# A change to a kernel

A Trainium2 kernel in Tile. Each change is traced through the code before it is run; then its result is given, and at the end why.

## The inputs

From the reference program:

~~~python
D_MODEL = 1024
BATCH = 1
SEQ = 2048
DEPTH = 1
DEC_BATCH = 8
DEC_SEQ = 16
PAST_LEN = 2048
CHUNK = 64
N_META = 16
A_HEADS = 8
A_HEAD_DIM = 64
A_WIDTH = A_HEADS * A_HEAD_DIM
A_DECAY_LORA = 64
A_AAA_LORA = 64
A_GATE_LORA = 128
A_COLS = 3 * A_WIDTH + A_DECAY_LORA + A_AAA_LORA + A_GATE_LORA
B_HEADS = 4
B_HEAD_DIM = 128
B_WIDTH = B_HEADS * B_HEAD_DIM
B_CONV = 4
B_COLS = 4 * B_WIDTH + 2 * B_HEADS
D_MIX = A_WIDTH + B_WIDTH
D_IN = A_COLS + B_COLS
D_FF = 2816
FFN_CONV = 3
RMS_EPS = 1e-6
GN_EPS = 64e-5
kernel_name = "hymba_rwkv7_mlstm_convffn_stream_step"
_first_inputs = setup_inputs
_narrow_inputs = setup_inputs
~~~

The reference program's inputs, by name, type and shape:

~~~text
x_prompt: float32 [1, 2048, 1024]
x_sample: float32 [8, 16, 1024]
state_rwkv_shift: float32 [1, 8, 1792]
state_rwkv_wkv: float32 [1, 8, 8, 64, 64]
state_mlstm_conv: float32 [1, 8, 3, 1024]
state_mlstm_C: float32 [1, 8, 4, 128, 128]
state_mlstm_n: float32 [1, 8, 4, 128]
state_mlstm_m: float32 [1, 8, 4]
state_ffn_conv: float32 [1, 8, 2, 2816]
meta_tokens: float32 [16, 1024]
norm_mix: float32 [1, 1024]
w_in: float32 [1, 1024, 3848]
a_mu: float32 [1, 1792]
a_w0: float32 [1, 512]
a_w2: float32 [1, 64, 512]
a_a0: float32 [1, 512]
a_a2: float32 [1, 64, 512]
a_g2: float32 [1, 128, 512]
a_k_k: float32 [1, 512]
a_k_a: float32 [1, 512]
a_r_k: float32 [1, 512]
a_ln_w: float32 [1, 512]
a_ln_b: float32 [1, 512]
b_conv_w: float32 [1, 4, 1024]
b_conv_b: float32 [1, 1024]
b_i_bias: float32 [1, 4]
b_f_bias: float32 [1, 4]
b_hn_w: float32 [1, 512]
w_out: float32 [1, 1024, 1024]
norm_ffn: float32 [1, 1024]
w_up: float32 [1, 1024, 5632]
ffn_conv_w: float32 [1, 3, 2816]
ffn_conv_b: float32 [1, 2816]
w_down: float32 [1, 2816, 1024]
norm_final: float32 [1024]
~~~

## The kernel

This version passes the check below. Parts that the changes do not touch are left out, as marked.

~~~python
import math
from contextlib import ExitStack
import numpy as np
import concourse.bass as bass
import concourse.tile as tile
from concourse import mybir
from concourse._compat import with_exitstack
F32 = mybir.dt.float32
F32R = mybir.dt.float32r
AF = mybir.ActivationFunctionType
ALU = mybir.AluOpType
PSUM = bass.MemoryType.PSUM
DRAM = bass.MemoryType.DRAM
D = 1024
KD = D // 128
NS, LS = 8, 16
NSAMP = NS * LS
NMETA = 16
SEQ = 2048
NT = NSAMP + NMETA + SEQ
PAD = 48
N0 = 272
NW = 384
SEGS = [(0, N0)] + [(N0 + i * NW, NW) for i in range(5)]
GROUPS = [[0, 1], [2, 3], [4, 5]]
FF = 2816
NFF = FF // 128
CHUNKS = [(0, 5), (5, 10), (10, 14), (14, 18), (18, 22)]
EPS = 1e-6
GN_EPS = 64e-5
NEG = -1.0e30
DK = 128 ** -0.5
CDEC = -0.5 * math.exp(-0.5)
def staggered(segs, lag):
    return [(t - i * lag, g) for t in range(KD + lag * (len(segs) - 1)) for i, g in enumerate(segs) if 0 <= t - i * lag < KD]
PAR = {}
_o = 0
# ... lines 38 to 41 left out
NPAR = _o
CT_R, CT_K, CT_V, CT_WA, CT_G, CT_Q2, CT_K2, CT_V2, CT_O2, CT_GATE = 0, 4, 8, 12, 13, 14, 18, 22, 26, 30
def consts():
    c = {}
    p = np.arange(128)
    s, t = p % 64, np.arange(64)
    c["ident"] = np.eye(128)
    c["id64"] = (s[:, None] == t[None]).astype(float)
    st, inc = (s[:, None] < t[None]), (s[:, None] <= t[None])
    blk = (s[:, None] // 16 == t[None] // 16)
    c["msk"] = np.concatenate([st, inc, st & blk, inc & blk], 1)
    lev = []
    for l in (4, 5):
        m = 1 << l
        lev.append((s[:, None] // (2 * m) == t[None] // (2 * m)) & ((s[:, None] // m) % 2 == 0) & ((t[None] // m) % 2 == 1))
    c["lev"] = np.concatenate(lev, 1)
    j = np.arange(128)
    ok = p[:, None] <= j[None]
    oks = ok & (p[:, None] // 16 == j[None] // 16)
    c["mm"] = np.concatenate([np.where(ok, 0.0, NEG), np.where(oks, 0.0, NEG)], 1)
    c["seq8"] = (p[:, None] // 16 == np.arange(8)[None])
    c["seq4"] = (s[:, None] // 16 == np.arange(4)[None])
    c["blk"] = (p[:, None] // 64 == j[None] // 64)
    c["one"] = np.ones((128, 1))
    c["id16"] = np.broadcast_to(np.eye(16).reshape(1, 256), (128, 256))
    off, o = {}, 0
    arrs = []
    for k, v in c.items():
        v = np.ascontiguousarray(v, dtype=np.float32)
        off[k] = (o, v.shape[1])
        o += v.shape[1]
        arrs.append(v)
    return np.concatenate(arrs, 1), off
CONST, COFF = consts()
@with_exitstack
def trunk_kernel(ctx: ExitStack, tc: tile.TileContext, A):
    nc = tc.nc
    V, S, G, T = nc.vector, nc.scalar, nc.gpsimd, nc.tensor
    cp = ctx.enter_context(tc.tile_pool(name="cp", bufs=1))
    dr = ctx.enter_context(tc.tile_pool(name="dr", bufs=1, space=DRAM))
    wp = ctx.enter_context(tc.tile_pool(name="wp", bufs=1))
    big = ctx.enter_context(tc.tile_pool(name="big", bufs=4))
    cst = cp.tile([128, CONST.shape[1]], F32, name="cst")
    par = cp.tile([128, NPAR], F32, name="par")
    late = []
    def C(n, rows=128):
        o, w = COFF[n]
        return cst[:rows, o:o + w]
    def PR(n, i, w=1):
        o = PAR[n][0]
        return par[:, o + i:o + i + w]
    mhalf = cp.tile([128, 8], F32, name="mhalf")
    V.memset(mhalf, -0.5)
    ident, id64, blk, one = C("ident"), C("id64"), C("blk"), C("one")
    def derived(n, w, op):
        t = cp.tile([128, w], F32, name="d_" + n)
        late.append(lambda: op(t))
        return t
    def half(n):
        w = PAR[n][1]
        return derived(n, w, lambda t: V.tensor_scalar(t, PR(n, 0, w), 0.5, None, op0=ALU.mult))
# ... lines 103 to 106 left out
    yd = [dr.tile([128, KD, n], F32, name=f"yd{s}") for s, (_, n) in enumerate(SEGS)]
    def f32(ap):
        return ap.bitcast(F32)
    def mmd(out, lhsT, rhs, start=True, stop=True):
        for h in (0, 64):
            T.matmul(out[h:h + 64], lhsT[h:h + 64], rhs[h:h + 64], start=start, stop=stop)
    def gemm(ps, pairs):
        n = len(pairs)
        for i, (wh, wl, xh, xl) in enumerate(pairs):
            T.matmul(ps, wh, xh, start=(i == 0), stop=False)
            T.matmul(ps, wh, xl, start=False, stop=False)
            T.matmul(ps, wl, xh, start=False, stop=(i == n - 1))
    def tok_tiles(n):
        return [(o, min(128, n - o)) for o in range(0, n, 128)]
    def rs_bcast(ps, ss, rs, n):
        G.tensor_scalar(rs, ss, 1.0 / D, EPS, op0=ALU.mult, op1=ALU.add)
        G.tensor_tensor(rs, rs, mhalf[:, :3], op=ALU.pow)
        for i, (o, r) in enumerate(tok_tiles(n)):
            T.matmul(ps[:, o:o + r], rs[:r, i:i + 1].to_broadcast([r, 128]), ident[:r, :r], start=True, stop=True)
    def split_acts(name, n, src=None, scale=None, raws=None):
        hi, lo = (big.tile([128, KD, NW], F32R, name=name + x, tag="big") for x in ("hi", "lo"))
        for k0 in range(0, KD, 2):
            raw = raws[k0 // 2] if raws else wp.tile([128, 2, NW], F32, name="xraw", tag="xraw", bufs=2)
            if src is not None:
                nc.sync.dma_start(raw[:, :, :n], src[:, k0:k0 + 2])
            if scale is not None:
                for j in range(2):
                    scale(raw[:, j, :n], k0 + j)
            S.copy(hi[:, k0:k0 + 2, :n], raw[:, :, :n])
            V.tensor_tensor(lo[:, k0:k0 + 2, :n], raw[:, :, :n], f32(hi[:, k0:k0 + 2, :n]), op=ALU.subtract)
        return hi, lo
    def load_w(src, cache=None):
        nk = src.shape[1]
        w = wp.tile([128, 2, KD, 128], F32R, name="w", tag="w", bufs=3)
        hi, lo = w[:, 0], w[:, 1]
        if cache in WC:
            nc.gpsimd.dma_start(w, WC[cache][:])
            return hi, lo
        raw = wp.tile([128, KD, 128], F32, name="wraw", tag="wraw", bufs=2)
        nc.sync.dma_start(raw[:, :nk], src)
        S.copy(hi[:, :nk], raw[:, :nk])
        V.tensor_tensor(lo[:, :nk], raw[:, :nk], f32(hi[:, :nk]), op=ALU.subtract)
        if cache is not None:
            WC[cache] = dr.tile([128, 2, KD, 128], F32R, name=f"wc{cache}")
            nc.scalar.dma_start(f32(WC[cache][:]), f32(w))
        return hi, lo
    WC = {}
    with ExitStack() as p1:
        pool = lambda n, b, **k: p1.enter_context(tc.tile_pool(name=n, bufs=b, **k))
        kp = pool("kp", 1)
        ep = pool("ep", 1)
        sp = pool("sp", 2)
        stp = pool("stp", 2)
        ps = pool("ps", 1, space=PSUM)
        def pt(tag, shape=(128, 512), bufs=None):
            b = {"gm": 2, "a": 1, "m": 2, "iv": 1, "ch": 2}[tag]
            return ps.tile(list(shape), F32, name="ps_" + tag, tag=tag, bufs=b)
        raws = [ep.tile([128, 2, NW], F32, name=t, tag=t, bufs=2) for t in ("kb", "ar", "kb", "ar")]
        for i, raw in enumerate(raws):
            (nc.sync, nc.scalar)[i % 2].dma_start(raw[:, :, :N0], A["xT"][:, 2 * i:2 * i + 2, :N0])
        nc.scalar.dma_start(par, A["par"])
        nc.sync.dma_start(cst, A["cst"])
        for op in late:
            op()
        lw2 = kp.tile([128, 2, 512], F32, name="lw2")
        nc.sync.dma_start(lw2, A["lora"])
        shs = kp.tile([128, 14, 8], F32, name="shs")
        nc.sync.dma_start(shs, A["st_shift"])
        cvs = kp.tile([128, 8, 8, 3], F32, name="cvs")
        nc.sync.dma_start(cvs, A["st_conv"])
        ns0 = kp.tile([128, 4, 8], F32, name="ns0")
        nc.sync.dma_start(ns0, A["st_n"])
        gb = kp.tile([4, 10], F32, name="gb")
        nc.sync.dma_start(gb, A["gb"])
        so_sh = kp.tile([128, 14, 9], F32, name="so_sh")
        so_cv = kp.tile([128, 8, 9, 3], F32, name="so_cv")
        so_m = kp.tile([4, 9], F32, name="so_m")
        h_sh = kp.tile([128, 14], F32, name="h_sh")
        h_cv = kp.tile([128, 8, 3], F32, name="h_cv")
        mp = kp.tile([4, 1], F32, name="mp")
        V.memset(mp, 0.0)
        s0 = [big.tile([128, KD * NW], F32, name=f"s0{i}", tag="big") for i in range(2)]
        cns2 = [t[:, 0:1056].rearrange("p (q e) -> p q e", e=132) for t in s0]
        zs2 = [t[:, 1056:1568].rearrange("p (q d) -> p q d", d=64) for t in s0]
        uv = s0[0][:, 1568:2080].rearrange("p (a q d) -> p a q d", a=2, d=64)
        sz2 = [t[:, 2080:2336].rearrange("p (i t) -> p i t", i=2) for t in s0]
        cq = s0[0][:, 2336:2464]
        qn = s0[0][:, 2464:2592]
        ve = s0[1][:, 2336:2336 + 516].rearrange("p (q e) -> p q e", e=129)
        zrow = kp.tile([4, 1], F32, name="zrow")
        V.memset(zrow, 0.0)
        stk = kp.tile([128, NW], F32, name="stk")
        V.memset(stk, 0.0)
        Z = []
        CN = []
        for u in range(4):
            z = stp.tile([128, 64], F32, name=f"z{u}")
            V.memset(z, 0.0)
            Z.append(z)
            cn = stp.tile([128, 132], F32, name=f"cn{u}")
            V.memset(cn, 0.0)
            CN.append(cn)
        def build_h0():
            n = SEGS[0][1]
            acc = et("gg")
            for k in range(KD):
                q = et(("rm", "km", "vm")[k % 3]) if k else acc
                S.activation(q[:, :n], raws[k // 2][:, k % 2, :n], AF.Square)
                if k:
                    V.tensor_tensor(acc[:, :n], acc[:, :n], q[:, :n], op=ALU.add)
            ss = sp.tile([128, 3], F32, name="ss")
            rs = sp.tile([128, 3], F32, name="rs")
# ... lines 219 to 226 left out
            return split_acts("h", n, None, lambda r, k: V.scalar_tensor_tensor(
                r, r, PR("nm", k), rb[:, :n], op0=ALU.mult, op1=ALU.mult), raws)
        def build_h(s):
            c0, n = SEGS[s]
            tt = tok_tiles(n)
            ss = sp.tile([128, 3], F32, name="ss")
            rs = sp.tile([128, 3], F32, name="rs")
            if n % 128:
                G.memset(ss, 1.0)
            for i, (o, r) in enumerate(tt):
                xt = wp.tile([128, D], F32, name="xt", tag="wraw", bufs=2)
                nc.sync.dma_start(xt[:r], A["x"][c0 + o:c0 + o + r])
                S.activation(xt[:r], xt[:r], AF.Square, accum_out=ss[:r, i:i + 1])
            rb = pt("m")
            rs_bcast(rb, ss, rs, n)
            return split_acts("h", n, A["xT"][:, :, c0:c0 + n], lambda r, k: V.scalar_tensor_tensor(
                r, r, PR("nm", k), rb[:, :n], op0=ALU.mult, op1=ALU.mult))
        def proj(w, h, s):
            n = SEGS[s][1]
            p = pt("gm")
            gemm(p[:, :n], [(w[0][:, k], w[1][:, k], h[0][:, k, :n], h[1][:, k, :n]) for k in range(KD)])
            return p
        def et(tag, w=NW, bufs=2):
            return ep.tile([128, w], F32, name=tag, tag=tag, bufs=bufs)
        def mcols(s):
            return 320 if s == 0 else NW
        def shifted(w, h, s, ct, out):
            n = SEGS[s][1]
            p = proj(w, h, s)
            pb = et("pb", 388, 2)
            last = s == len(SEGS) - 1
            parts = []
# ... lines 259 to 274 left out
            for cur, prev, o in parts:
                S.activation(o, cur, AF.Copy, scale=mu1[:, ct:ct + 1])
                V.scalar_tensor_tensor(o, prev, PR("mu", ct), o, op0=ALU.mult, op1=ALU.add)
        def eparts(s):
            return [(0, 8, 16, 0), (128, 3, 64, 136)] if s == 0 else [(0, 6, 64, 0)]
        def gates(w, h, s):
            n, m = SEGS[s][1], mcols(s)
            p = proj(w, h, s)
            li, lf, b, ga, gB = (et(t, NW, 1)[0:4] for t in ("th", "ta", "cs", "bf", "sq"))
            ng = ep.tile([4, NW], F32, name="g_ng", tag="g_ng", bufs=2)
            blks = [(0, 8, 16), (128, 3, 64)] if s == 0 else [(0, 3, 128)]
            if s == 0:
                cols = [((0, 128), (0, 128)), ((128, N0), (176, 320))]
                V.memset(li[:, 128:176], NEG)
            else:
                cols = [((0, n), (0, n))]
            for (a0, a1), (b0, b1) in cols:
                S.activation(li[:, b0:b1], p[0:4, a0:a1], AF.Identity, bias=gb[:, 0:1])
                S.activation(lf[:, b0:b1], p[32:36, a0:a1], AF.Identity, bias=gb[:, 1:2])
# ... lines 294 to 297 left out
            if s == 0:
                V.memset(lf[:, 128:176], 0.0)
            chunks = [(o + i * bl, bl) for o, nb, bl in blks for i in range(nb)]
            for o, bl in chunks:
                V.tensor_tensor_scan(b[:, o:o + bl], one[0:4].to_broadcast([4, bl]), lf[:, o:o + bl], 0.0, op0=ALU.mult, op1=ALU.add)
            V.tensor_tensor(stk[0:4, :m], li[:, :m], b[:, :m], op=ALU.subtract)
            g = stk[0:4]
            for o, bl in chunks:
                V.tensor_tensor_scan(ga[:, o:o + bl], zrow.to_broadcast([4, bl]), g[:, o:o + bl], NEG, op0=ALU.add, op1=ALU.max)
            decs = sp.tile([4, 11], F32, name="decs")
            m0t = sp.tile([4, 4], F32, name="m0t")
            di = 0
            for o, nb, bl in blks:
                w3 = lambda t: t[:, o:o + nb * bl].rearrange("p (b t) -> p b t", t=bl)
                end = lambda t: w3(t)[:, :, bl - 1]
                if nb == 8:
                    m0 = gb[:, 2:10]
                    V.tensor_tensor(so_m[:, 0:8], m0, end(ga), op=ALU.max)
                    V.tensor_tensor(so_m[:, 0:8], so_m[:, 0:8], end(b), op=ALU.add)
                else:
# ... lines 318 to 321 left out
                    if s == len(SEGS) - 1:
                        V.tensor_copy(so_m[:, 8:9], m0t[:, 3:4])
                m0b = m0.unsqueeze(2).to_broadcast([4, nb, bl])
                V.tensor_tensor(w3(ga), w3(ga), m0b, op=ALU.max)
                gl = end(ga)
                V.tensor_tensor(decs[:, di:di + nb], m0, gl, op=ALU.subtract)
                V.tensor_tensor(w3(gB), w3(g), gl.unsqueeze(2).to_broadcast([4, nb, bl]), op=ALU.subtract)
                S.activation(w3(stk[32:36]), w3(gB), AF.Exp)
                V.tensor_tensor(w3(gB), m0b, w3(ga), op=ALU.subtract)
# ... lines 331 to 336 left out
            tm = ep.tile([128, 4, 4, 4], F32, name="g_tm", tag="g_tm", bufs=2)
            for i, (o, L, _) in enumerate(mchunks(s)):
# ... lines 339 to 341 left out
                else:
                    T.matmul(q[:L, :128], stk[:, o:o + L], ident, start=True, stop=True)
                q4 = q[:L, :128].rearrange("p (k e) -> p k e", e=32)[:, :, 0:4]
                S.copy(tm[:L, i], q4)
                V.tensor_scalar(tm[:L, i, 1], tm[:L, i, 1], DK, None, op0=ALU.mult)
            q = pt("m")
            dec = ep.tile([128, 4, 11], F32, name="g_dec", tag="g_dec", bufs=2)
            for hh in range(4):
                T.matmul(q[:, hh * 16:hh * 16 + di], ident[0:4, hh:hh + 1].to_broadcast([4, 128]), decs[:, :di], start=True, stop=True)
            S.copy(dec[:, :, :di], q[:, :64].rearrange("p (h e) -> p h e", e=16)[:, :, :di])
            return ng, tm, dec
        def mchunks(s):
            return [(0, 128, 1), (128, 64, 0), (192, 64, 0), (256, 64, 0)] if s == 0 else [(i * 128, 128, 0) for i in range(3)]
        def store_y(u, s, y):
            n = SEGS[s][1]
            if s == 0:
                nc.sync.dma_start(yd[s][:, u, 0:128], y[:, 0:128])
                nc.sync.dma_start(yd[s][:, u, 128:N0], y[:, 176:320])
            else:
                nc.sync.dma_start(yd[s][:, u], y[:, :n])
        def rwkv(u, s, ws, h, lo1, lo2):
            m = mcols(s)
            rm, km, vm = et("rm"), et("km"), et("vm")
            for w, ct, o in ((ws[1], CT_K + u, km), (ws[0], CT_R + u, rm), (ws[2], CT_V + u, vm)):
                shifted(w, h, s, ct, o)
            us = slice(u * 128, (u + 1) * 128)
            pw = pt("gm")
            T.matmul(pw[:, :m], lw2[0:64, 0, us], lo1[0:64, :m], start=True, stop=True)
            th = et("th", NW, 1)
            S.activation(th[:, :m], pw[:, :m], AF.Tanh, bias=w0h[:, u:u + 1], scale=0.5)
            pa = pt("gm")
            T.matmul(pa[:, :m], lw2[64:128, 0, us], lo1[64:128, :m], start=True, stop=True)
            ta = et("ta", NW, 1)
            S.activation(ta[:, :m], pa[:, :m], AF.Tanh, bias=a0h[:, u:u + 1], scale=0.5)
            pg = pt("gm")
            T.matmul(pg[:, :m], lw2[:, 1, us], lo2[:, :m], start=True, stop=True)
            gg = et("gg")
            S.copy(gg[:, :m], pg[:, :m])
            parts = eparts(s)
            def ev(t, p, a):
                o, nb, bl, eo = p
                return t[:, eo:eo + nb * (bl + 1)].rearrange("p (b t) -> p b t", t=bl + 1)[:, :, a:a + bl]
            def cv(t, p):
                o, nb, bl, eo = p
                return t[:, o:o + nb * bl].rearrange("p (b t) -> p b t", t=bl)
            V.tensor_scalar(th[:, :m], th[:, :m], CDEC, CDEC, op0=ALU.mult, op1=ALU.add)
            cs = et("cs", NW, 1)
            e1 = et("e1", 392, 2)
            for p in parts:
                o, nb, bl, eo = p
                G.memset(e1[:, eo:eo + nb * (bl + 1)].rearrange("p (b t) -> p b t", t=bl + 1)[:, :, 0:1], 1.0)
                for i in range(nb):
                    w = slice(o + i * bl, o + (i + 1) * bl)
                    V.tensor_tensor_scan(cs[:, w], one.to_broadcast([128, bl]), th[:, w], 0.0, op0=ALU.mult, op1=ALU.add)
                S.activation(ev(e1, p, 1), cv(cs, p), AF.Exp)
            S.activation(cs[:, :m], cs[:, :m], AF.Exp, scale=-1.0)
            pls = sp.tile([128, 11], F32, name="pls", tag="pls", bufs=3)
            if s == 0:
                G.tensor_copy(pls[:, 0:8].unsqueeze(2), e1[:, :136].rearrange("p (b t) -> p b t", t=17)[:, :, 16:17])
            pn, eo = (3, 136) if s == 0 else (6, 0)
            G.tensor_copy(pls[:, 11 - pn:].unsqueeze(2), e1[:, eo:eo + pn * 65].rearrange("p (b t) -> p b t", t=65)[:, :, 64:65])
            kf, bf = ta, et("bf", NW, 1)
            V.tensor_scalar(bf[:, :m], ta[:, :m], kk2[:, u:u + 1], kk2[:, u:u + 1], op0=ALU.mult, op1=ALU.add)
            V.tensor_scalar(kf[:, :m], ta[:, :m], ka2[:, u:u + 1], ka1[:, u:u + 1], op0=ALU.mult, op1=ALU.add)
            sq = et("sq", NW, 1)
            S.activation(sq[:, :m], km[:, :m], AF.Square, scale=PR("k_k", u))
            kb = ep.tile([128, 2, NW], F32, name="kb", tag="kb", bufs=2)
            ar = ep.tile([128, 2, NW], F32, name="ar", tag="ar", bufs=2)
            kE = cs
            G.tensor_tensor(kE[:, :m], km[:, :m], cs[:, :m], op=ALU.mult)
            for p in parts:
                V.scalar_tensor_tensor(cv(ar[:, 0], p), cv(km, p), PR("k_k", u), ev(e1, p, 0), op0=ALU.mult, op1=ALU.mult)
                G.tensor_tensor(cv(ar[:, 1], p), cv(rm, p), ev(e1, p, 1), op=ALU.mult)
            V.tensor_tensor(kb[:, 0, :m], kE[:, :m], bf[:, :m], op=ALU.mult)
            V.tensor_tensor(kb[:, 1, :m], kE[:, :m], kf[:, :m], op=ALU.mult)
            G.tensor_tensor(kf[:, :m], km[:, :m], kf[:, :m], op=ALU.mult)
            V.scalar_tensor_tensor(rm[:, :m], rm[:, :m], PR("r_k", u), kf[:, :m], op0=ALU.mult, op1=ALU.mult)
# ... lines 419 to 423 left out
            r2 = sp.tile([128, 6], F32, name="r2")
            V.tensor_scalar(r2[:, :nch], pq[:, :nch], 1e-12, None, op0=ALU.add)
            V.reciprocal(r2[:, :nch], r2[:, :nch])
            if s == 0:
# ... lines 428 to 430 left out
                for q in range(8):
                    mmd(psz[:, :, q * 16:(q + 1) * 16], zs[:, q], ar[:, :, q * 16:(q + 1) * 16])
                S.copy(sz, psz)
            cgroups = [[0, 1], [2, 3], [4]] if s == 0 else [[0, 1], [2, 3], [4, 5]]
            ad = dr.tile([6, 128, 16], F32, name=f"ad{u}_{s}")
            cm = sp.tile([128, 6, 16], F32, name="cm", tag="cm", bufs=1)
            SC, SG = {}, {}
            for cg in cgroups:
                smp = s == 0 and cg[0] == 0
                k = len(cg)
                psS = pt("a", (128, 2, 2, 128))
                for i, c in enumerate(cg):
                    for X in range(2):
                        mmd(psS[:, i, X], kb[:, X, cl(c)], ar[:, :, cl(c)])
                mk = C("msk")[:, 128:256] if smp else C("msk")[:, 0:128]
                sc = sp.tile([128, 2, 448], F32, name="scs", tag="scs", bufs=6)
                for i, c in enumerate(cg):
                    V.scalar_tensor_tensor(sc[:, i, 0:128], psS[:, i, 0], r2[:, c:c + 1], mk, op0=ALU.mult, op1=ALU.mult)
                dg = sp.tile([128, 2, 4, 16], F32, name="dg", tag="dg", bufs=1)
                V.tensor_tensor(dg[:, :k], sc[:, :k, 0:64].rearrange("p c (b j) -> p c b j", j=16),
                                C("seq4").unsqueeze(1).unsqueeze(3).to_broadcast([128, k, 4, 16]), op=ALU.mult)
                V.tensor_reduce(cm[:, cg[0]:cg[0] + k], dg[:, :k].rearrange("p c b j -> p c j b"), axis=mybir.AxisListType.X, op=ALU.add)
                V.tensor_tensor(sc[:, :k, 320:448], psS[:, :k, 1], mk.unsqueeze(1).to_broadcast([128, k, 128]), op=ALU.mult)
                psT = pt("a", (128, 3, 128))
                gc = slice(cg[0] * 64, (cg[-1] + 1) * 64)
                for j, src in enumerate((kb[:, 0, gc], kb[:, 1, gc], vm[:, gc])):
                    if k == 2:
                        T.transpose(psT[:, j], src, ident)
                    else:
                        T.matmul(psT[:64, j], src, ident, start=True, stop=True)
                for i, c in enumerate(cg):
                    for q in range(2):
                        S.copy(sc[q * 64:q * 64 + 64, i, 128:320].rearrange("p (j d) -> p j d", d=64), psT[i * 64:i * 64 + 64, :, q * 64:q * 64 + 64])
                V.tensor_tensor(sc[:, :k, 128:192], sc[:, :k, 128:192], r2[:, cg[0]:cg[0] + k].unsqueeze(2).to_broadcast([128, k, 64]), op=ALU.mult)
                SG[cg[0]] = sc
                for i, c in enumerate(cg):
                    SC[c] = sc[:, i]
            pb = pt("a")
            T.matmul(pb[:, :m], blk, rm[:, :m], start=True, stop=True)
            bo = et("bo")
            V.tensor_tensor(bo[:, :m], pb[:, :m], vm[:, :m], op=ALU.mult)
            nb = 8 * nch
            bt = sp.tile([48, 16, 16], F32, name="bt", tag="bt", bufs=1)
            nc.sync.dma_start(ad[:nch].rearrange("c p j -> p c j"), cm[:, :nch])
            nc.sync.dma_start(bt[:nb].rearrange("q i j -> q (i j)"), ad[:nch].rearrange("c (g i) j -> (c g) (i j)", i=16))
            tb = sp.tile([48, 2, 16, 16], F32, name="tb", tag="tb", bufs=1)
            tmp = sp.tile([48, 64], F32, name="ttmp", tag="ttmp", bufs=1)
            G.tensor_copy(tb[:nb, 0], C("id16")[:nb].rearrange("p (i j) -> p i j", j=16))
            for j in range(15):
                x, y = 15 - j, j + 1
                tv = tmp[:nb, :x * y].rearrange("p (x y) -> p x y", y=y)
                G.tensor_tensor(tv, bt[:nb, j, j + 1:].unsqueeze(2).to_broadcast([nb, x, y]),
                                tb[:nb, 0, j, :y].unsqueeze(1).to_broadcast([nb, x, y]), op=ALU.mult)
                G.tensor_tensor(tb[:nb, 0, j + 1:, :y], tb[:nb, 0, j + 1:, :y], tv, op=ALU.subtract)
            G.tensor_copy(tb[:nb, 1], tb[:nb, 0].rearrange("p i j -> p j i"))
            td = dr.tile([2, nb, 256], F32, name=f"td{u}_{s}")
            nc.sync.dma_start(td[:].rearrange("a q e -> q a e"), tb[:nb].rearrange("p a i j -> p a (i j)"))
            ct = sp.tile([128, 2 * nch, 16], F32, name="ct", tag="ct", bufs=1)
            nc.sync.dma_start(ct, td[:].rearrange("a (c g) (i j) -> (g i) (a c) j", g=8, j=16))
            TAg = []
            for cg in cgroups:
                TA = sp.tile([128, 2, 2, 64], F32, name="TA", tag="TA", bufs=6)
                TAg.append(TA)
                k, c0 = len(cg), cg[0]
                for a in range(2):
                    G.tensor_tensor(TA[:, a, :k].rearrange("p c (b j) -> p c b j", j=16),
                                    ct[:, a * nch + c0:a * nch + c0 + k].unsqueeze(2).to_broadcast([128, k, 4, 16]),
                                    C("seq4").unsqueeze(1).unsqueeze(3).to_broadcast([128, k, 4, 16]), op=ALU.mult)
            def chain():
                st = sp.tile([128, 6, 6], F32, name="bst")
                mv = sp.tile([128, 6, 2], F32, name="bmv")
                yn = et("yn", NW, 2)
                def levels(cg, TA):
                    k, c0 = len(cg), cg[0]
                    if s > 0 or c0 > 0:
                        cL = sp.tile([128, 2, 2, 64], F32, name="cL", tag="cL", bufs=2)
                        lev = C("lev").rearrange("p (l t) -> p l t", t=64)
                        for i, c in enumerate(cg):
                            V.tensor_tensor(cL[:, :, i], SC[c][:, 0:64].unsqueeze(1).to_broadcast([128, 2, 64]), lev, op=ALU.mult)
                        for l in range(2):
                            pi = pt("iv", (128, 2, 2, 64))
                            for i, c in enumerate(cg):
                                mmd(pi[:, 0, i], cL[:, l, i], TA[:, 0, i])
                            wv = sp.tile([128, 2, 64], F32, name="wv", tag="wv")
                            S.copy(wv[:, :k], pi[:, 0, :k])
                            pj = pt("iv", (128, 2, 2, 64))
                            for i, c in enumerate(cg):
                                mmd(pj[:, 0, i], TA[:, 1, i], wv[:, i])
                                if l == 0:
                                    mmd(pj[:, 1, i], wv[:, i], TA[:, 1, i])
                            V.tensor_tensor(TA[:, :2 - l, :k], TA[:, :2 - l, :k], pj[:, :2 - l, :k], op=ALU.subtract)
                    pp = pt("iv", (128, 2, 128))
                    for i, c in enumerate(cg):
                        mmd(pp[:, i], TA[:, 0, i], SC[c][:, 64:192])
                    S.activation(SG[c0][:, :k, 64:192], pp[:, :k], AF.Copy, scale=-1.0)
                for gi, cg in enumerate(cgroups):
                    levels(cg, TAg[gi])
                    smp = s == 0 and cg[0] == 0
                    for i, c in enumerate(cg):
# ... lines 530 to 534 left out
                        else:
                            mmd(pw[:, :64], ar[:, 0, cl(c)], Z[u], start=False, stop=True)
                        wt = sp.tile([128, 64], F32, name="wt", tag="wt")
                        S.copy(wt, pw[:, :64])
# ... lines 539 to 545 left out
                        else:
# ... lines 547 to 550 left out
                            zf = sp.tile([128, 64], F32, name="zf", tag="zf")
                            S.activation(zf, Z[u], AF.Copy, scale=pl)
                            zn = stp.tile([128, 64], F32, name=f"z{u}")
# ... lines 554 to 573 left out
            def post(st, mv, yn):
                rs = sp.tile([128, 6], F32, name="brs")
# ... lines 576 to 595 left out
        def conv4(w, h, s, j, out):
# ... lines 597 to 615 left out
            m = mcols(s)
            ac = et("th", NW, 1)
            for view, o in parts:
                av = ac[:, :128].rearrange("p (s t) -> p s t", t=16) if (s == 0 and len(view(0).shape) == 3) else (ac[:, 128:320] if s == 0 else ac[:, :n])
                V.tensor_scalar(av, view(3), cwh[:, 24 + j:25 + j], cbh[:, j:j + 1], op0=ALU.mult, op1=ALU.add)
                for i in (2, 1, 0):
                    V.scalar_tensor_tensor(av, view(i), cwh[:, i * 8 + j:i * 8 + j + 1], av, op0=ALU.mult, op1=ALU.add)
            t = et("ta", NW, 1)
            S.activation(t[:, :m], ac[:, :m], AF.Tanh)
            V.scalar_tensor_tensor(out[:, :m], t[:, :m], 1.0, ac[:, :m], op0=ALU.add, op1=ALU.mult)
        def mlstm(hd, s, ws, h, gt):
            ng, tm, dec = gt
            n, m = SEGS[s][1], mcols(s)
            qs, ks, vs = et("rm"), et("km"), et("vm")
            conv4(ws[0], h, s, hd, qs)
            conv4(ws[1], h, s, 4 + hd, ks)
            cols = [((0, 128), (0, 128)), ((128, N0), (176, 320))] if s == 0 else [((0, n), (0, n))]
            p = proj(ws[2], h, s)
            og = et("og", NW, 1)
            if s == 0:
                G.memset(vs[:, 128:176], 0.0)
# ... lines 637 to 640 left out
            for (a0, a1), (b0, b1) in cols:
                S.activation(og[:, b0:b1], p[:, a0:a1], AF.Tanh, scale=0.5)
            V.tensor_scalar(og[:, :m], og[:, :m], hnh[:, hd:hd + 1], hnh[:, hd:hd + 1], op0=ALU.mult, op1=ALU.add)
            chs = mchunks(s)
            nd = ep.tile([128, 4, 132], F32, name="nd", tag="nd", bufs=1)
            ss = sp.tile([128, 4], F32, name="mss")
            for i, (o, L, smp) in enumerate(chs):
                cc = slice(o, o + L)
                psT = pt("m", (128, 2, 128))
                for j, src in enumerate((vs, ks)):
                    if L == 128:
                        T.transpose(psT[:, j], src[:, cc], ident)
                    else:
                        T.matmul(psT[:L, j], src[:, cc], ident, start=True, stop=True)
                vt = sp.tile([128, 132], F32, name="vt", tag="vt")
                G.memset(vt[:, 128:129], 1.0)
                S.copy(vt[:L, :128], psT[:L, 0])
                kw = sp.tile([128, 128], F32, name="kw", tag="kw")
                S.activation(kw[:L], psT[:L, 1], AF.Copy, scale=tm[:L, i, 1, hd:hd + 1])
                psS = pt("m", (128, 2, 128))
                T.matmul(psS[:L, 0, :L], ks[:, cc], qs[:, cc], start=True, stop=True)
                T.matmul(psS[:L, 1, :L], ident[0:4, hd:hd + 1].to_broadcast([4, L]), ng[:, cc], start=True, stop=True)
                wv = sp.tile([128, 128], F32, name="mw", tag="mw")
                mk = C("mm")[:L, 128:128 + L] if smp else C("mm")[:L, 0:L]
                V.scalar_tensor_tensor(wv[:L, :L], psS[:L, 1, :L], tm[:L, i, 0, hd:hd + 1], mk, op0=ALU.add, op1=ALU.min)
                S.activation(wv[:L, :L], wv[:L, :L], AF.Exp)
                V.scalar_tensor_tensor(wv[:L, :L], psS[:L, 0, :L], DK, wv[:L, :L], op0=ALU.mult, op1=ALU.mult)
                if smp:
                    cns = cns2[hd % 2]
                    nc.sync.dma_start(cns[:, :, :128], A["st_C"][hd])
                    G.tensor_copy(cns[:, :, 128:129], ns0[:, hd].unsqueeze(2))
                    V.tensor_tensor(qn.rearrange("p (q t) -> p q t", t=16), qs[:, cc].rearrange("p (q t) -> p q t", t=16),
                                    ns0[:, hd].unsqueeze(2).to_broadcast([128, 8, 16]), op=ALU.mult)
                    psq = pt("m")
                    for q in range(8):
# ... lines 676 to 679 left out
                if smp:
                    T.transpose(pn[:, 1, :128], cq, ident)
                    T.matmul(pn[:, 1, 128:129], qn, one, start=True, stop=True)
                else:
                    T.matmul(pn[:L, 1, :129], qs[:, cc], CN[hd][:, :129], start=True, stop=True)
                ti = sp.tile([128, 132], F32, name="ti", tag="ti")
                S.activation(ti[:L, :129], pn[:L, 1, :129], AF.Copy, scale=tm[:L, i, 2, hd:hd + 1])
                V.tensor_tensor(nd[:L, i, :129], pn[:L, 0, :129], ti[:L, :129], op=ALU.add)
                S.activation(ti[:L, :128], nd[:L, i, :128], AF.Square, accum_out=ss[:L, i:i + 1])
                if smp:
                    for q0, q1 in ((0, 3), (3, 6), (6, 8)):
                        k, w = q1 - q0, (q1 - q0) * 129
                        V.tensor_tensor(ve[:, :k], vt[:, :129].unsqueeze(1).to_broadcast([128, k, 129]),
                                        C("seq8")[:, q0:q1].unsqueeze(2).to_broadcast([128, k, 129]), op=ALU.mult)
                        pc = pt("m")
                        T.matmul(pc[:, :w], kw, ve[:, :k].rearrange("p q d -> p (q d)"), start=True, stop=True)
                        for q in range(q0, q1):
                            V.scalar_tensor_tensor(cns[:, q, :129], cns[:, q, :129], dec[:, hd, q:q + 1],
                                                   pc[:, (q - q0) * 129:(q - q0 + 1) * 129], op0=ALU.mult, op1=ALU.add)
                    nc.scalar.dma_start(A["o_sC"][hd], cns[:, :, :129])
                else:
                    di = i + 7 if s == 0 else i
                    pc = pt("m")
                    T.matmul(pc[:, :129], kw[:L], vt[:L, :129], start=True, stop=True)
                    cn = stp.tile([128, 132], F32, name=f"cn{hd}")
                    V.scalar_tensor_tensor(cn[:, :129], CN[hd][:, :129], dec[:, hd, di:di + 1], pc[:, :129], op0=ALU.mult, op1=ALU.add)
                    CN[hd] = cn
            fb = sp.tile([128, 4, 3], F32, name="mfb")
            batches = [(0, 1, 128), (1, 4, 64)] if s == 0 else [(0, 3, 128)]
# ... lines 709 to 719 left out
            for i, (o, L, smp) in enumerate(chs):
                V.tensor_scalar(nd[:L, i, :128], nd[:L, i, :128], fb[:L, i, 2:3], None, op0=ALU.mult)
                if L == 128:
                    T.transpose(pyt[:, o:o + L], nd[:, i, :128], ident)
                else:
                    T.matmul(pyt[:, o:o + L], nd[:L, i, :128], ident[:L, :L], start=True, stop=True)
            y = et("yo", NW, 2)
            V.tensor_tensor(y[:, :m], pyt[:, :m], og[:, :m], op=ALU.mult)
            store_y(4 + hd, s, y)
        slots = [(s, u, u) for s in range(len(SEGS)) for u in range(4)]
        slots = slots[:-2] + [(5, 2, None), (5, 3, 2), (5, None, 3)]
        pend = None
        h = build_h0()
        for s, u, hd in slots:
            post = pend() if pend else None
            pend = None
            if u == 0:
                m = mcols(s)
                lo1 = et("lo1", NW, 1)
                shifted(load_w(A["w_in"][CT_WA], CT_WA), h, s, CT_WA, lo1)
                S.activation(lo1[0:64, :m], lo1[0:64, :m], AF.Tanh)
                lo2 = et("lo2", NW, 1)
                shifted(load_w(A["w_in"][CT_G], CT_G), h, s, CT_G, lo2)
                S.activation(lo2[:, :m], lo2[:, :m], AF.Tanh, scale=0.5)
# ... lines 744 to 746 left out
            if u == 0:
                gt = gates(load_w(A["w_in"][CT_GATE], CT_GATE), h, s)
            if hd is not None:
                mlstm(hd, s, [load_w(A["w_in"][c + hd], c + hd) for c in (CT_Q2, CT_K2, CT_V2, CT_O2)], h, gt)
            if post:
                post()
# ... lines 753 to 755 left out
                h = hn_
        for u in range(4):
            nc.scalar.dma_start(A["o_pwkv"][u], Z[u])
            nc.scalar.dma_start(A["o_pC"][u], CN[u][:, :129])
        nc.scalar.dma_start(A["o_shift"], so_sh)
        nc.scalar.dma_start(A["o_conv"], so_cv)
        nc.scalar.dma_start(A["o_m"], so_m)
    with ExitStack() as p2:
        pool = lambda n, b, **k: p2.enter_context(tc.tile_pool(name=n, bufs=b, **k))
        kp = pool("kp2", 1)
        accp = pool("acc", 4)
        gp = pool("gp", 1)
        ep = pool("ep2", 2)
        sp = pool("sp2", 2)
        ps = pool("ps2", 1, space=PSUM)
        def pt(tag, shape=(128, 512)):
            b = {"up": 4, "dn": 3, "rb": 1}[tag]
            return ps.tile(list(shape), F32, name="pf_" + tag, tag=tag, bufs=b)
        fst = kp.tile([128, NFF, 8, 2], F32, name="fst")
        nc.scalar.dma_start(fst, A["st_ffn"])
        h_f = kp.tile([128, NFF, 2], F32, name="h_f")
        so_ffn = kp.tile([128, NFF, 9, 2], F32, name="so_ffn")
        def square_sum(acc, src, k, n):
            if k == 0:
                S.activation(acc[:, :n], src, AF.Square)
                return
            q = ep.tile([128, NW], F32, name="nsq", tag="nsq")
            S.activation(q[:, :n], src, AF.Square)
            (V if k == KD - 1 else G).tensor_tensor(acc[:, :n], acc[:, :n], q[:, :n], op=ALU.add)
        def rstd(acc, n):
            pr = pt("rb")
            tt = tok_tiles(n)
            ss = sp.tile([128, 3], F32, name="ss")
            rs = sp.tile([128, 3], F32, name="rs")
# ... lines 790 to 798 left out
        def mm(tag, w, x, n):
            p = pt(tag)
            gemm(p[:, :n], [(w[0][:, i], w[1][:, i], xh, xl) for i, (xh, xl) in enumerate(x)])
            return p[:, :n]
        def kparts(h, n):
            return [(h[0][:, k, :n], h[1][:, k, :n]) for k in range(KD)]
        CM = max(b - a for a, b in CHUNKS)
        for segs in GROUPS:
            X, H, Q = {}, {}, {}
            for s in segs:
                c0, n = SEGS[s]
                X[s] = accp.tile([128, KD, NW], F32, name="x2", tag="x2")
                nc.scalar.dma_start(X[s][:, :, :n], A["xT"][:, :, c0:c0 + n])
                H[s] = split_acts("y", n, yd[s])
                Q[s] = ep.tile([128, NW], F32, name="nacc", tag="nacc")
            W = {}
# ... lines 815 to 821 left out
            for s in segs:
# ... lines 823 to 826 left out
                Q[s] = ep.tile([128, NW], F32, name="nacc", tag="nacc")
            for f0, f1 in CHUNKS:
                gl = {}
                for f in range(f0, f1):
                    wu, wg = load_w(A["w_up"][f]), load_w(A["w_up"][NFF + f])
                    for s in segs:
# ... lines 833 to 835 left out
                        ub = ep.tile([128, 388], F32, name="ub", tag="ub")
                        ac = ep.tile([128, NW], F32, name="ac", tag="ac")
# ... lines 838 to 857 left out
                        th = ep.tile([128, NW], F32, name="fth", tag="fth")
# ... lines 859 to 861 left out
                        gh = gp.tile([128, NW], F32R, name="gh", tag="g", bufs=4 * CM + 6)
                        gw = gp.tile([128, NW], F32R, name="gw", tag="g", bufs=4 * CM + 6)
# ... lines 864 to 866 left out
                W = {}
# ... lines 868 to 883 left out
_OUTS = {"o_y": (128, KD, NT), "o_shift": (128, 14, 9), "o_conv": (128, 8, 9, 3), "o_m": (4, 9),
# ... lines 885 to 892 left out
    def vec(v):
        return v.reshape(-1, 128).T
# ... lines 895 to 903 left out
    def tiles(w):
        return w.reshape(w.shape[0] // 128, 128, w.shape[1] // 128, 128).transpose(2, 1, 0, 3)
# ... lines 906 to 938 left out
    return tuple(np.ascontiguousarray(v) for v in r)
def kernel(**inputs):
# ... lines 941 to 945 left out
    for name, a in layout(inputs).items():
        arrays[f"in_{name}_dram"] = a
        aps[name] = nc.dram_tensor(f"in_{name}_dram", a.shape, F32, kind="ExternalInput").ap()
    for name, shape in _OUTS.items():
        aps[name] = nc.dram_tensor(f"out_{name}_dram", shape, F32, kind="ExternalOutput").ap()
# ... lines 951 to 955 left out
~~~

## The check

Each version is built for the chip and then run in the instruction-level simulator with its race detector on. The run must end, and the outputs must be finite and agree with the reference within bounds. A version can fail by a data race, a semaphore race, a deadlock, NaN or inf, wrong values, a read of memory that it has not written, or a refusal by the build. The simulator fills memory that was never written with NaN and refuses most reads of bytes that still belong to an earlier tile. Tile gives a tile its slot at its first write; tiles of one tag take their slots in the order in which the code first writes them, while other ready work may be reordered; a deadlock over slots is found when the kernel is built.

## Change 1, to the kernel above

~~~diff
--- before.py
+++ after.py
@@ -137,7 +137,7 @@
         return hi, lo
     def load_w(src, cache=None):
         nk = src.shape[1]
-        w = wp.tile([128, 2, KD, 128], F32R, name="w", tag="w", bufs=3)
+        w = wp.tile([128, 2, KD, 128], F32R, name="w", tag="w", bufs=4)
         hi, lo = w[:, 0], w[:, 1]
         if cache in WC:
             nc.gpsimd.dma_start(w, WC[cache][:])
~~~

### Trace

1. The diff has one hunk. In `load_w`, `w = wp.tile([128, 2, KD, 128], F32R, ... tag="w", bufs=3)` becomes `bufs=4`. It touches pool `wp`, tag `w`, in SBUF. No shape, index, PSUM tag, DMA or engine changes.

2. Does a fourth slot disturb ordering or lifetimes? The writers stay `nc.gpsimd.dma_start(w, WC[cache][:])`, or `S.copy(hi...)` with `V.tensor_tensor(lo...)`. The readers stay the `V.tensor_tensor` that subtracts `hi`, the `gemm` matmuls and the cache store. Calls 0, 1, 2 take three slots as before. Call 3 takes the new one, and call 4 is the first to reuse a slot, after the accessors of tile 0. The mlstm call builds four weights in one list, which would now all be resident. A later reuse only relaxes waits, so no race or slot cycle follows.

3. Is there a semaphore question? None is written by hand in the printed code, and Tile generates them. Operands and engines are unchanged.

4. That leaves space. One `w` slot is 2\*8\*128\*4 = 8192 B per partition, so the tag grows from 24576 to 32768 B. The Trainium skill's SBUF page gives 224 KiB active minus 16 KiB descriptor scratch, about 208 KiB = 212992 B. Growth is large enough to require a sum.

5. Outer pools, open during p1:
 - `cst`: 128+64+256+128+256+8+4+128+1+256 = 1229 columns, 4916 B.
 - `wp`: `xraw` 2\*3072 = 6144, `w` 32768, `wraw` 2\*4096 = 8192.
 - `big`: 4\*12288 = 49152.
 - Sum 101172 B. `par` (NPAR is left out), the derived tiles and `mhalf` come on top.

6. `kp`: `lw2` 4096, `shs` 448, `cvs` 768, `ns0` 128, `gb` 40, `so_sh` 504, `so_cv` 864, `so_m` 36, `h_sh` 56, `h_cv` 96, `mp` and `zrow` 8, `stk` 1536. Sum 8580 B.

7. `ep`:
 - `kb` and `ar` at 2\*3072 each: 12288.
 - `gg`, `rm`, `km`, `vm`, `bo`, `yn`, `yo` at 2\*1536 each: 21504.
 - `pb` 3104, `e1` 3136, `g_ng` 3072, `g_tm` 512, `g_dec` 352: 10176.
 - `th`, `ta`, `cs`, `bf`, `sq`, `og`, `lo1`, `lo2` at 1536: 12288.
 - `nd` 2112.
 - Sum 58368 B.

8. `sp`, default two slots:
 - `scs` 6\*3584 = 21504, `TA` 6\*1024 = 6144, `cL` 2048.
 - `cm` 384, `dg` 512, `bt` 1024, `tb` 2048, `ttmp` 256, `ct` 768. Tiles of 48 partitions still cost these bytes everywhere.
 - `wv` 1024, `wt` 512, `zf` 512, `vt` 1056, `kw` 1024, `mw` 1024, `ti` 1056.
 - `ss`, `rs` 48; `decs` 88; `m0t` 32; `pls` 132; `r2` 48; `bst` 288; `bmv` 96; `brs` 48; `mss` 32; `mfb` 96. These make 908.
 - Sum 29696+4992+6208+908 = 41804 B.

9. `stp`: names `z0`..`z3` give 4\*2\*256 = 2048, and `cn0`..`cn3` give 4\*2\*528 = 4224. Sum 6272 B.

10. Could some of these pools be closed when others open? `kp`, `ep`, `sp` and `stp` are all entered on `p1`, while `cp`, `wp` and `big` are on `ctx`. All are open together. The total is 101172+8580+58368+41804+6272 = 216196 B. That exceeds 212992 by 3204 B before `par`, the derived tiles, padding and any tile in left-out lines, all of which only add.

11. Does the same sum agree with the passing version? With three slots it is 208004 B, leaving 4988 B for `par`, derived and hidden tiles. Those are narrow columns, so a fit is plausible. The sum is consistent with a kernel packed nearly full, which cannot absorb 8192 B.

12. Phase 2 has different pools: `acc` 49152 and tag `g` 26\*1536 = 39936, beside the outer 101172, already 190260 B before `ep2` and `kp2`. Its remaining lines are partly left out. The verdict does not need it.

13. Weighing: ordering closes by slot reuse in step 2, and the only fault is the SBUF total in p1. It is certain on every schedule, because it precedes any run. The forecast is that the build refuses the kernel for lack of space.

Verdict before the run: the build refuses it (chance of passing: 4 in 100).

### Result

The version was refused by the build.

~~~text
ValueError: Not enough space for pool "stp" with 6.25 kb per partition, max_allocated=0 in MemoryType.SB. There was 0.625 kb per partition left
  Pool allocated at kernel.py:155
  line 952, in kernel: trunk_kernel(tc, aps)
~~~

## Trying a fix

Step 10 already found this overflow. In the message, `stp` asks for 6.25 kb, which is 6400 B once each `cn` tile of 528 B is padded to 544 B, and 0.625 kb is left. The shortfall is therefore 5760 B. Halving the staging tags `wraw` and `xraw` frees 4096 + 3072 = 7168 B, in both phases.

~~~diff
--- before.py
+++ after.py
@@ -127,5 +127,5 @@
         hi, lo = (big.tile([128, KD, NW], F32R, name=name + x, tag="big") for x in ("hi", "lo"))
         for k0 in range(0, KD, 2):
-            raw = raws[k0 // 2] if raws else wp.tile([128, 2, NW], F32, name="xraw", tag="xraw", bufs=2)
+            raw = raws[k0 // 2] if raws else wp.tile([128, 2, NW], F32, name="xraw", tag="xraw", bufs=1)
             if src is not None:
                 nc.sync.dma_start(raw[:, :, :n], src[:, k0:k0 + 2])
@@ -143,5 +143,5 @@
             nc.gpsimd.dma_start(w, WC[cache][:])
             return hi, lo
-        raw = wp.tile([128, KD, 128], F32, name="wraw", tag="wraw", bufs=2)
+        raw = wp.tile([128, KD, 128], F32, name="wraw", tag="wraw", bufs=1)
         nc.sync.dma_start(raw[:, :nk], src)
         S.copy(hi[:, :nk], raw[:, :nk])
@@ -235,5 +235,5 @@
                 G.memset(ss, 1.0)
             for i, (o, r) in enumerate(tt):
-                xt = wp.tile([128, D], F32, name="xt", tag="wraw", bufs=2)
+                xt = wp.tile([128, D], F32, name="xt", tag="wraw", bufs=1)
                 nc.sync.dma_start(xt[:r], A["x"][c0 + o:c0 + o + r])
                 S.activation(xt[:r], xt[:r], AF.Square, accum_out=ss[:r, i:i + 1])
~~~

The freed 7168 B cover the missing 5760 B with 1408 B over, and `w` keeps four slots. Every printed `wraw` or `xraw` tile has its last reader before the next tile of its tag is written, so one slot forms no cycle. Phase 2 holds only 1024 B more than in the passing version, which likely fits. The risk is a left-out user of either tag, or a phase 2 that was already nearly full. Chance of passing: 86 in 100.

The patched version passed the check.

The run confirms that the pools now fit with `w` at four slots, and that the outputs agree; the patched version was not run on a chip. The patch cures the overflow for the check. It gives up the second staging slot of `wraw` and `xraw`, so a new load into either tag waits for the last reader of the tile before. Neither cut alone would do: 4096 B and 3072 B are each less than the missing 5760 B. The forecast rightly marked phase 2 as likely, since some of its lines are left out.

## Why change 1 failed

The deciding rule is the message's: a pool must fit in what the open pools leave. `wp` is entered on `ctx` and stays open while the `p1` pools are placed, and `stp` is the last of these in SBUF, so the growth of `w` lands on it. Before the change, `stp` fitted at this point with 8192 − 5760 = 2432 B to spare.

On a chip. The build refuses this version, so no program exists and nothing reaches a chip.

The trace in hindsight. Step 10 decided it, adding the pools open together in `p1` to a total above 212992 B.

Step 9, "Sum 6272 B", counts the tiles before padding: the pool is reserved at 6400 B. Step 10's "exceeds 212992 by 3204 B" was stated before `par`, derived tiles and padding; the message gives 5760 B.

Step 10 did not need the left-out sizes (`NPAR`, derived tiles, hidden tiles), since they only add to a total already too large. Step 11, "leaving 4988 B for `par`, derived and hidden tiles", leaves out the padding, which that room also had to hold. Step 12 left phase 2 open, and the message does not reach it. The patched version passed, so phase 2 fits there, but with 7168 B less in `wp` than the failing version; whether phase 2 would have fitted without those cuts is not shown.

To carry over. When a change raises `bufs` on a tag, add up, for each phase in which its pool is open, all the pools open together, with each slot padded, and compare the total with the usable space. The pool that the build refuses may be a later one than the pool that grew.
